# A change to a kernel

A Trainium2 kernel in raw Bass. Each change is traced through the code before it is run; then its result is given, and at the end why.

## The inputs

From the reference program:

~~~python
D_MODEL = 1024
BATCH = 1
SEQ = 512
DEPTH = 2
CTX_LEN = 256
GRID_W = 64
N_MIXERS = 3
EXPAND = 2
D_INNER = EXPAND * D_MODEL
EPS = 1e-6
DIFF_DH = 64
DIFF_VDH = 2 * DIFF_DH
DIFF_HEADS = D_INNER // DIFF_VDH
ATTN_QBLOCK = 128
ROPE_THETA = 10000.0
NA_DH = 64
NA_HEADS = D_INNER // NA_DH
NA_WIN_H = 8
NA_WIN_W = 16
NA_QCB = NA_WIN_W
NA_BAND = 2 * NA_WIN_W
NA_NCB = GRID_W // NA_QCB
MLSTM_HEADS = 4
MLSTM_DH = D_INNER // MLSTM_HEADS
MLSTM_CONV = 4
MLSTM_CONV_PAD = (2, 1)
QKV_BLOCK = 4
QKV_NBLK = D_INNER // QKV_BLOCK
MLSTM_CHUNK = 64
F32 = jnp.float32
CHUNK = 64
N_META = 16
PAD = 2 * CHUNK - N_META
LEAD = PAD + N_META
Q_BLOCK = 128
N_A_LAYERS = DEPTH // 2
N_B_LAYERS = DEPTH - N_A_LAYERS
NEG = -1e30
DN_HEADS = D_MODEL // 128
DN_DK = 128
DN_DV = 128
DN_KW = DN_HEADS * DN_DK
DN_VW = DN_HEADS * DN_DV
CONV_K = 4
MLA_HEADS = D_MODEL // 128
QK_NOPE = 128
QK_ROPE = 64
QK_DIM = QK_NOPE + QK_ROPE
V_HEAD = 128
MLA_VW = MLA_HEADS * V_HEAD
KV_RANK = D_MODEL // 4
def setup_inputs(seed=0):
    out = dict(first_inputs(seed))
    for name, value in second_inputs(seed + 1).items():
        if name != "x":
            out[name + "_2"] = value
    return out
def setup_inputs(seed=0):
    import zlib
    import numpy as np
    out = dict(_drawn_inputs(seed))
    spreads = {}
    factors = {'mod_b': 2.733,
     'norm_g': 8.0,
     'a_qn_g': 8.0,
     'a_kn_g': 8.0,
     'a_lam': 8.0,
     'a_subln_g': 8.0,
     'b_qn_g': 8.0,
     'b_kn_g': 8.0,
     'b_rpb': 8.0,
     'a_norm_2': 6.797,
     'a_o_gain_2': 8.0,
     'kv_norm_2': 8.0,
     'kv_latent_norm_2': 8.0,
     'k_gain_2': 8.0,
     'b_norm_2': 8.0,
     'b_q_latent_norm_2': 8.0,
     'b_q_gain_2': 8.0}
    for name, (base, spread) in spreads.items():
        noise = np.random.default_rng([zlib.crc32(name.encode()), seed]).standard_normal(out[name].shape)
        drawn = base * np.exp(spread * noise) if base else spread * noise
        out[name] = jnp.asarray(drawn.astype(out[name].dtype))
    for name, factor in factors.items():
        out[name] = (out[name] * factor).astype(out[name].dtype)
    return out
~~~

## The kernel

This version passes the check below. Parts that the changes do not touch are left out, as marked.

~~~python
from contextlib import ExitStack
import numpy as np
import concourse.bass as bass
from concourse import mybir
F32 = mybir.dt.float32
BF16 = mybir.dt.bfloat16
ALU = mybir.AluOpType
ACT = mybir.ActivationFunctionType
AX_X = mybir.AxisListType.X
P = 128
D = 1024
KD = D // P
# ... lines 13 to 284 left out
class DiffMixer:
# ... lines 286 to 387 left out
    def tensor(self, pe):
        nc, s = self.nc, self.s
        def project(x, a0, a1):
            b, t = x // NT, x % NT
            if a0 == 0:
                if t == 0:
                    pe.wait_ge(self.w_loaded[b % 2], 16 * (b // 2 + 1))
                if x >= 2:
                    pe.wait_ge(self.evac, x - 1)
            w = s.w[:, b % 2, :].rearrange("p (a n) -> p a n", a=KD)
            for a in range(a0, a1):
                ins = nc.tensor.matmul(s.psP[:, x % 2, :], s.uT[:, a, t * P:(t + 1) * P], w[:, a, :],
                                       start=(a == 0), stop=(a == KD - 1))
            if a1 == KD:
                ins.then_inc(self.done, 1)
# ... lines 403 to 485 left out
        for i, x, y in self.turns():
            if i == 0:
                pe.wait_ge(opening.late_rows, len(opening.late_place))
            if i is not None:
                scores(i)
            if x is not None:
                opening.tensor_before(pe, x)
                project(x, 0, 6)
            if y is not None:
                out_part(y, 0, 6)
            if i is not None:
# ... lines 497 to 499 left out
            if x is not None:
                project(x, 6, KD)
                opening.tensor_after(pe, x)
            if y is not None:
                out_part(y, 6, KD)
            if i is not None:
# ... lines 506 to 513 left out
    def scalar(self, act):
# ... lines 515 to 557 left out
        for i, x, y in self.turns():
# ... lines 559 to 565 left out
            if last is not None:
                squares(last)
            if i is not None:
                exponentials(i)
            if x is not None and x >= 2:
                copy_heads(x - 2)
            if i is not None:
# ... lines 573 to 618 left out
    def vector(self, dve):
# ... lines 620 to 651 left out
        def evacuate(x):
# ... lines 653 to 657 left out
            elif kind == "z":
# ... lines 659 to 714 left out
        for i, x, y in self.turns():
# ... lines 716 to 719 left out
            if i is None:
                opening.late_vector(dve, x)
            last = self.STEPS - 1 if y == 0 else (x - 1 if x else None)
            heads = last is not None and self.step(last)[1] in "kq"
            if i is not None:
# ... lines 725 to 727 left out
            if i is not None:
                weights(i)
            if last is not None:
# ... lines 731 to 1040 left out
class NearMixer:
# ... lines 1042 to 1147 left out
    def load(self, sp, b, n):
# ... lines 1149 to 1152 left out
        elif b:
# ... lines 1154 to 1205 left out
    def tensor(self, pe, order, table_out):
        nc, s, norm, H = self.nc, self.s, self.norm, self.H
        def project(m):
            j, a = divmod(m, 4)
            x, p = j // 7, self.ORDER[j % 7]
            g, kind, pr = self.step(x)
            b, first, _ = self.chunk(x)
            if a == 0:
                if j >= 4:
                    pe.wait_ge(self.parts, self.read(j - 4))
                if first and p in (1, 2, 3):
                    pe.wait_ge(self.w_in_sem[p - 1], 16 * (b + 1))
                if first and p in (6, 7, 4):
                    pe.wait_ge(self.ts, 4 * b + {6: 2, 7: 3, 4: 4}[p])
                if b == 0:
                    if p == 1:
                        pe.wait_ge(norm.dve_done, 2 * pr + 1)
                    elif p == 2:
                        pe.wait_ge(norm.act_done, 2 * pr + 1)
                    elif p in (6, 3, 7):
                        pe.wait_ge(norm.sums, 4 * pr + {6: 2, 3: 3, 7: 4}[p])
                    elif p == 4:
                        pe.wait_ge(norm.act_done, 2 * pr + 2)
            if p in (1, 2, 4, 7):
                k, t = {1: (a, 0), 2: (4 + a, 0), 4: (4 + a, 1), 7: (a, 1)}[p]
                tokens = s.uT[:, k, :].rearrange("p (i t n) -> p i t n", t=2, n=P)[:, :, t, :]
            else:
                tokens = s.us[:, {5: 0, 6: 1, 3: 2}[p], a, :, :]
            if p in (1, 2, 3, 7):
                k, c = {1: (a, 0), 2: (4 + a, 0), 3: (4 + a, 1), 7: (a, 1)}[p]
                w = s.w[:, k, H * c:H * (c + 1)]
            else:
                w = s.wt[:, {5: 0, 6: 1, 4: 2}[p], a, :]
            if kind == "z":
                lhsT, rhs = w[:, pr * P:(pr + 1) * P], tokens[:, 0:2, :]
                out = s.psP[:, j % 4, 0:H].rearrange("p (i n) -> p i n", n=P)
            else:
                lhsT, rhs, out = tokens[:, pr, :], w, s.psP[:, j % 4, 0:H]
            ins = nc.tensor.matmul(out, lhsT, rhs, start=(a == 0), stop=(a == 3))
            if a == 3:
                ins.then_inc(self.done, 1)
# ... lines 1247 to 1261 left out
        def products(m0, m1):
            for m in range(m0, m1):
                if m < self.PRODUCTS:
                    project(m)
# ... lines 1266 to 1438 left out
    def weight_sum(self, dve, b, n):
# ... lines 1440 to 1447 left out
        elif n == 2:
# ... lines 1449 to 1451 left out
        elif n == 3:
# ... lines 1453 to 1472 left out
    def add_part(self, dve, j):
# ... lines 1474 to 1488 left out
        elif p == 2:
            dve.wait_ge(self.parts, n + 1)
            nc.vector.tensor_tensor(c11, part, ps, ALU.add).then_inc(self.parts, 1)
        elif p == 6:
            nc.vector.tensor_tensor(part, part, ps, ALU.add).then_inc(self.parts, 1)
        elif p == 5:
            dve.wait_ge(self.parts, n + 3)
            nc.vector.tensor_tensor(c22, part, ps, ALU.add).then_inc(self.parts, 1)
        elif p == 3:
            dve.wait_ge(self.parts, n + 4)
            nc.vector.tensor_tensor(c12, c22, ps, ALU.add).then_inc(self.parts, 1)
        elif p == 7:
# ... lines 1501 to 1505 left out
    def add_parts(self, dve, i, early):
        for j in (self.early if early else self.late)[i]:
# ... lines 1508 to 1513 left out
            elif first and p in (2, 6):
# ... lines 1515 to 1520 left out
            elif n:
# ... lines 1522 to 1845 left out
                ins = nc.vector.tensor_scalar(s.uT[:, b, chunk_cols(t)], self.place(t, b), self.gcol[:, b:b + 1], None, ALU.mult)
            ve.done(ins, "uT%d" % t)
        normed(0)
        for t in range(1, CH):
            normed(t)
            evacuate(t - 1)
        evacuate(LT)
        dve.wait_ge(te.sem, te.at("taps"))
        ve.done(nc.vector.tensor_copy(s.cw[:, :, :, :].rearrange("p c h k -> p (c h k)"), s.ps[:, 4, 0:96]), "cw")
        dve.wait_ge(self.const_in, 16 * self.N_CONST)
        chain.mark(nc.vector.tensor_scalar(self.gain, self.gain, 0.5, None, ALU.mult))
        chain.mark(nc.vector.tensor_copy(s.neg[:, :], self.neg))
    def gates_T(self, pe):
        nc, s, ac, te = self.nc, self.s, self.ac, self.te
        pe.wait_ge(ac.sem, ac.at("gates"))
        pe.wait_ge(self.ve.sem, self.ve.at("memsets"))
        for t in range(CH):
            ins = nc.tensor.transpose(s.ps[0:chunk_len(t), 7, t * 16:(t + 1) * 16], self.gates[:, chunk_cols(t)],
                                      s.ident[0:16, 0:16])
        te.done(ins, "gates_T")
    def vector_gates(self, dve):
        nc, s, te, ac, ve, row, chain = self.nc, self.s, self.te, self.ac, self.ve, self.row, self.chain
        dve.wait_ge(te.sem, te.at("gates_T"))
        ve.done(nc.vector.tensor_tensor(row(TMP), self.ba_ps[:, 1], self.dtb.unsqueeze(2).to_broadcast([P, NH, CH]), ALU.add), "x")
        dve.wait_ge(ve.sem, ve.at("x"))
        chain.step(nc.vector.tensor_scalar(row(G), row(TMP), -1.0, None, ALU.mult))
        ve.done(nc.vector.tensor_tensor(row(G), row(G), row(TMP), ALU.min), "absx")
        dve.wait_ge(ac.sem, ac.at("exp_alog"))
        ve.done(nc.vector.tensor_scalar(row(G), row(G), 1.0, None, ALU.add), "onep")
        dve.wait_ge(ac.sem, ac.at("ln"))
        chain.step(nc.vector.scalar_tensor_tensor(row(G), row(TMP), 0.0, row(G), ALU.max, ALU.add))
        ve.done(nc.vector.scalar_tensor_tensor(row(G), row(G), -1.0, self.alog.unsqueeze(2).to_broadcast([P, NH, CH]),
                                               ALU.mult, ALU.mult), "gmul")
        dve.wait_ge(ve.sem, ve.at("gmul"))
        ve.done(nc.vector.tensor_scalar(s.sm[:, G, :, 0], s.sm[:, G, :, 0], self.valid, None, ALU.mult), "g")
        ve.done(nc.vector.tensor_scalar(row(BETA), row(BETA), 0.5, 0.5, ALU.mult, ALU.add), "beta")
    def scalar_gates(self, act):
        nc, ve, row = self.nc, self.ve, self.row
        ac = self.ac
        act.wait_ge(ve.sem, ve.at("x"))
        ac.done(nc.scalar.activation(row(BETA), self.ba_ps[:, 0], ACT.Tanh, scale=0.5), "beta_tanh")
        act.wait_ge(ve.sem, ve.at("absx"))
        ac.done(nc.scalar.activation(row(G), row(G), ACT.Exp), "exp_x")
        act.wait_ge(self.const_in, 16 * self.N_CONST)
        ac.done(nc.scalar.activation(self.alog, self.alog, ACT.Exp), "exp_alog")
        act.wait_ge(ve.sem, ve.at("onep"))
        ac.done(nc.scalar.activation(row(G), row(G), ACT.Ln), "ln")
    def gate_sums(self, pe):
        nc, s, ac, ve, te = self.nc, self.s, self.ac, self.ve, self.te
        pe.wait_ge(ve.sem, ve.at("g"))
        g = self.row(G).rearrange("p h t -> p (h t)")
        nc.tensor.matmul(s.ps[:, 6, 0:NH * CH], s.masks[:, 0, :], g, start=True, stop=True)
        te.done(nc.tensor.matmul(s.ps[:, 6, NH * CH:2 * NH * CH], s.masks[:, LEVELS + 1, :], g, start=True, stop=True), "sums")
    def vector_decays(self, dve):
        nc, s, te, ac, ve, row, chain = self.nc, self.s, self.te, self.ac, self.ve, self.row, self.chain
        dve.wait_ge(te.sem, te.at("sums"))
        ve.done(nc.vector.tensor_copy(row(GC), self.sums_ps[:, 0]), "gc")
        dve.wait_ge(ve.sem, ve.at("gc"))
        ve.done(nc.vector.tensor_tensor(row(GL), self.sums_ps[:, 1], row(GC), ALU.subtract), "gdec")
        dve.wait_ge(ac.sem, ac.at("egl"))
        chain.mark(nc.vector.memset(row(QUARTER), 0.25))
        chain.mark(nc.vector.tensor_scalar(row(NBETA), row(BETA), -1.0, None, ALU.mult))
        chain.mark(nc.vector.tensor_scalar(row(NGC), row(GC), -1.0, None, ALU.mult))
        chain.mark(nc.vector.tensor_scalar(row(EG), row(EG), 0.5, None, ALU.mult))
        chain.mark(nc.vector.memset(s.ps[:, 6, 0:2 * CH], 0.0))
        chain.settle()
        ve.done(nc.vector.tensor_scalar(row(EDEC), row(EDEC), 0.5, None, ALU.mult), "facs")
    def scalar_decays(self, act):
        nc, ve, row = self.nc, self.ve, self.row
        ac = self.ac
        act.wait_ge(ve.sem, ve.at("gdec"))
        ac.done(nc.scalar.activation(row(EG), row(GC), ACT.Exp), "eg")
        ac.done(nc.scalar.activation(row(EDEC), row(GL), ACT.Exp), "edec")
        ac.done(nc.scalar.activation(row(EGL), self.sums_ps[:, 1], ACT.Exp), "egl")
    def gates_done(self, pe):
        pe.wait_ge(self.ve.sem, self.ve.at("facs"))
def load_head(sp, dst, w, h, w_in):
    for i in range(4):
        cols = slice((h + i * NH) * P, (h + i * NH + 1) * P)
        sp.dma_start(dst[:, :, i, :], w[:, cols].rearrange("(a p) n -> p a n", p=P)).then_inc(w_in[h % 2], 16)
# ... lines 1926 to 1931 stand in the diff
    def __init__(self, nc, sem, s, a, h2, h3, w_in, prepare):
        self.nc, self.s, self.a, self.h2, self.h3, self.w_in = nc, s, a, h2, h3, w_in
        self.prepare = prepare
        names = ("z", "z_copied", "conv", "conv_tanh", "silu", "gate_tanh", "gated_z")
        (self.z, self.zc, self.cn, self.ct, self.si, self.gt, self.gz) = (sem("dh_" + n) for n in names)
        names = ("squares", "square_sums", "sums_eps", "rstd", "factors", "log_decays", "decays", "kk",
                 "system", "kq", "attention", "keys_T", "keys_scaled", "values_T", "values_scaled", "first_level",
                 "first_inverse_T", "first_inverse", "first_copied")
        (self.sq, self.sm, self.se, self.rs, self.fa, self.gr, self.dm, self.kk, self.lt, self.kq, self.at,
         self.tk, self.kd, self.tv, self.vb, self.b1, self.x1, self.x1T, self.x1c) = (sem("df_" + n) for n in names)
        names = ("level", "bx", "bx_copied", "x", "xT", "x_subtracted", "xT_subtracted", "u0", "u0_scaled", "wT",
                 "wT_copied")
        (self.bt, self.bx, self.bc, self.xx, self.xt, self.xs, self.xts, self.u0, self.u0s, self.wd,
         self.wdc) = (sem("ds_" + n) for n in names)
        names = ("state_products", "u", "outputs", "state", "outputs_copied", "squares", "rstd_order", "rstd", "scaled",
                 "scaled_T", "gated")
        (self.ws, self.us, self.oo, self.st, self.oc, self.os, self.cr, self.cs, self.y, self.yT,
         self.fin) = (sem("dc_" + n) for n in names)
        self.wo_in, self.pm, self.pa, self.stored = (sem("do_" + n) for n in ("w_in", "part", "added", "stored"))
        self.parts = [(n, t, 0, NH - 2) for t in range(1, CH) for n in range(2)]
        self.rest = [(n, 0, 0, NH) for n in range(2)] + [(n, t, NH - 2, NH) for t in range(1, CH) for n in range(2)]
        self.OPEN = 7
        self.begun = [(k, e) for e in range(NH - 1) for k in range(2)] + [(k, NH - 2) for k in range(2, self.OPEN)]
        self.main = slice(N_META, TOK)
        self.first = slice(0, N_META)
    def turns(self):
        return range(-2, NH + 1)
    def heads(self, i):
        return [h if 0 <= h < NH else None for h in (i, i + 1, i + 2, i - 1)]
    def part_at(self, i, g):
        q = {1: 0, 3: 1, 4: 2, 5: 3, 7: 4, 9: 5, 10: 6, 11: 7}
        return q.get(g) if i == NH - 1 else None
    def level(self, g):
        return 2 + g // 2
    def out_bank(self, q):
        k = q - len(self.parts)
        return 4 + q % 3 if k < 0 else k % self.OPEN
    def chunks(self, l):
        return range(int(2 ** (l - 1) >= N_META), CH)
    def place(self, main, first, t):
        ps = self.s.ps
        return ps[0:N_META, first[0], first[1]:first[1] + N_META] if t == 0 else ps[:, main, (t - 1) * P:t * P]
    def sync(self, sp):
        s, w = self.s, self.a["a_w_in_2"][0]
        for h in range(2, NH):
            sp.wait_ge(self.z, 8 * (h - 1))
            load_head(sp, s.w[h % 2], w, h, self.w_in)
        w_out = self.a["a_w_out_2"][0].rearrange("(h p) n -> p h n", p=P)
        for n in range(2):
            sp.wait_ge(self.z, 8 * (NH - 1 + n))
            sp.dma_start(s.wo[n], w_out[:, :, n * BANK:(n + 1) * BANK]).then_inc(self.wo_in, 16)
        for k, (n, t, _, _) in enumerate(self.rest):
            sp.wait_ge(self.pa, len(self.parts) + k + 1)
            cols, r = slice(n * BANK, (n + 1) * BANK), chunk_cols(t)
            sp.dma_start(self.h3[r, cols], s.rows[0:chunk_len(t), t, cols]).then_inc(self.stored, 16)
# ... lines 1987 to 1997 stand in the diff
                    pe.wait_ge(self.zc, 6 * h0 + x0 + 1)
# ... lines 1999 to 2008 stand in the diff
            pe.wait_ge(self.sq, 2 * h + 2)
            if h:
                pe.wait_ge(self.x1c, h)
            if h >= 2:
                pe.wait_ge(self.u0s, h - 1)
            for r in range(2):
                for t in range(CH):
                    ins = nc.tensor.matmul(ps[0:chunk_len(t), 6, r * CH + t:r * CH + t + 1], s.sq[:, r, chunk_cols(t)],
                                           s.masks[:, LEVELS + 1, 0:1], start=True, stop=True)
            ins.then_inc(self.sm, 1)
        def log_decays(h):
            pe.wait_ge(self.se, h + 1)
            for t in range(CH):
                n = chunk_len(t)
                out = self.place(5, (6, P), t)
                nc.tensor.matmul(out, s.ident16[0:n, 0:n], s.neg[0:n, 0:n], start=True, stop=False)
                ins = nc.tensor.matmul(out, s.sm[0:n, G, h, t:t + 1].to_broadcast([n, n]), s.masks[0:n, 0, 0:n],
                                       start=False, stop=True)
            ins.then_inc(self.gr, 1)
        def key_products(h):
            pe.wait_ge(self.dm, h + 1)
            for t in range(CH):
                k = s.ck[:, h % 2, chunk_cols(t)]
                ins = nc.tensor.matmul(self.place(5, (6, P), t), k, k, start=True, stop=True)
            ins.then_inc(self.kk, 1)
        def query_products(h):
            pe.wait_ge(self.lt, h + 1)
            for t in range(CH):
                ins = nc.tensor.matmul(self.place(5, (6, P), t), s.ck[:, h % 2, chunk_cols(t)], s.cq[:, h % 4, chunk_cols(t)],
                                       start=True, stop=True)
            ins.then_inc(self.kq, 1)
        def token_rows(src, done):
            for t in range(CH):
                n = chunk_len(t)
                out = ps[0:N_META, 6, P:2 * P] if t == 0 else ps[:, 5, (t - 1) * P:t * P]
                ins = nc.tensor.transpose(out, src[:, chunk_cols(t)], s.ident[:, :])
            ins.then_inc(done, 1)
        def keys_T(h):
            pe.wait_ge(self.at, h + 1)
            token_rows(s.ck[:, h % 2, :], self.tk)
        def values_T(h):
            pe.wait_ge(self.kd, h + 1)
            pe.wait_ge(self.si, 3 * h + 3)
            token_rows(s.cv[:, h % 2, :], self.tv)
        def first_inverse(h):
            pe.wait_ge(self.vb, h + 1)
            pe.wait_ge(self.x1, h + 1)
            for t in range(CH):
                n = chunk_len(t)
                ins = nc.tensor.transpose(self.place(5, (6, P), t), s.XT[0:n, h % 2, chunk_cols(t)], s.ident[0:n, 0:n])
            ins.then_inc(self.x1T, 1)
        fold = {0: sums, 1: log_decays, 2: key_products, 4: query_products, 6: keys_T, 8: values_T, 10: first_inverse}
        def level_products(h, l):
            pe.wait_ge(self.bt, 6 * h + l - 1)
            if l == 2:
                pe.wait_ge(self.x1c, h + 1)
                if h:
                    pe.wait_ge(self.xts, 6 * h)
            else:
                pe.wait_ge(self.xs, 5 * h + l - 2)
                pe.wait_ge(self.xts, 6 * h + l - 2)
            for t in self.chunks(l):
                n, cols = chunk_len(t), chunk_cols(t)
                ins = nc.tensor.matmul(self.place(0, (3, 0), t), s.BT[0:n, cols], s.X[0:n, h % 2, cols], start=True, stop=True)
            ins.then_inc(self.bx, 1)
        def inverse_products(h, l):
            pe.wait_ge(self.bc, 6 * h + l - 1)
            if l == 2 and h:
                pe.wait_ge(self.wdc, h)
                pe.wait_ge(self.u0s, h)
            def x_product(t):
                n, cols = chunk_len(t), chunk_cols(t)
                return nc.tensor.matmul(self.place(1, (3, 16), t), s.XT[0:n, h % 2, cols], s.BX[0:n, cols],
                                        start=True, stop=True)
            def xT_product(t):
                n, cols = chunk_len(t), chunk_cols(t)
                return nc.tensor.matmul(self.place(2, (3, 32), t), s.BX[0:n, cols], s.XT[0:n, h % 2, cols],
                                        start=True, stop=True)
            if self.chunks(l)[0] == 0:
                x_product(0)
# ... lines 2089 to 2108 left out
                ins = nc.tensor.matmul(ps[:, 1, (t - 1) * P:t * P], s.kbe[:, h % 2, (t - 1) * P:t * P],
                                       s.XT[:, h % 2, chunk_cols(t)], start=True, stop=True)
            ins.then_inc(self.wd, 1)
        def scan(h, kind, t):
            n, j = chunk_len(t), CH * h + t
            rows = slice(0, n)
            if kind == "w":
                pe.wait_ge(self.oc, j)
                if t == 1:
                    pe.wait_ge(self.wdc, h + 1)
                nc.tensor.matmul(ps[:, 7, 0:P], s.wdT[:, (t - 1) * P:t * P], s.state[:, :], start=True, stop=True
                                 ).then_inc(self.ws, 1)
                return
            if t == 0:
                pe.wait_ge(self.u0s, h + 1)
                if h:
                    pe.wait_ge(self.fin, CH * h)
                u = s.u0[0:n, 0:P]
            else:
                pe.wait_ge(self.us, LT * h + t)
                if t >= 2:
                    pe.wait_ge(self.fin, CH * h + t - 1)
                u = s.u[:, t % 2, :]
                nc.tensor.matmul(ps[:, 7, P:2 * P], s.cq[:, h % 4, chunk_cols(t)], s.state[:, :], start=True, stop=True)
            if t < LT:
                nc.tensor.matmul(ps[:, 7, 2 * P:3 * P], s.kd[rows, h % 3, t * P:(t + 1) * P], u, start=True, stop=True)
            nc.tensor.matmul(ps[rows, 7, 0:P], s.attT[rows, h % 3, chunk_cols(t)], u, start=True, stop=True
                             ).then_inc(self.oo, 1)
        def gated_T(h, t):
            n, j = chunk_len(t), CH * h + t
            pe.wait_ge(self.y, j + 1)
            pe.wait_ge(self.oc, CH * h + min(t + 2, CH))
            if t == 4:
                pe.wait_ge(self.fin, j)
            nc.tensor.transpose(ps[:, 7, 3 * P:3 * P + n], s.y[0:n, t % 2, :], s.ident[0:n, 0:n]).then_inc(self.yT, 1)
        def begin_rest(j):
            k, e = self.begun[j]
            n, t, e0, _ = self.rest[k]
            if j == 0:
                pe.wait_ge(self.wdc, NH)
                pe.wait_ge(self.u0s, NH)
                pe.wait_ge(self.bc, 6 * NH)
                pe.wait_ge(self.xts, 6 * NH)
                pe.wait_ge(self.pa, len(self.parts))
            nc.tensor.matmul(ps[0:chunk_len(t), self.out_bank(len(self.parts) + k), :], s.yT[:, e, chunk_cols(t)],
                             s.wo[n][:, e, :], start=(e == e0), stop=False)
        def end_rest(k):
            n, t, e0, e1 = self.rest[k]
            if k >= self.OPEN:
                pe.wait_ge(self.pa, len(self.parts) + k - self.OPEN + 1)
            for e in range(e0 if k >= self.OPEN else e1 - 1, e1):
                ins = nc.tensor.matmul(ps[0:chunk_len(t), self.out_bank(len(self.parts) + k), :], s.yT[:, e, chunk_cols(t)],
                                       s.wo[n][:, e, :], start=(e == e0), stop=(e == e1 - 1))
            ins.then_inc(self.pm, 1)
        def out_products(k, n, t, e0, e1):
            b = self.out_bank(k)
            if k >= 3:
                pe.wait_ge(self.pa, k - 2)
            elif k == 0:
                pe.wait_ge(self.wo_in, 32)
                pe.wait_ge(self.gz, 2 * NH)
            else:
                pe.wait_ge(self.x1c, NH)
            m = chunk_len(t)
            for e in range(e0, e1):
                ins = nc.tensor.matmul(ps[0:m, b, :], s.yT[:, e, chunk_cols(t)], s.wo[n][:, e, :], start=(e == e0),
                                       stop=(e == e1 - 1))
            ins.then_inc(self.pm, 1)
        for i in self.turns():
            hs, hf, hp, hc = self.heads(i)
            for g in range(self.SLOTS):
                if hs is not None:
                    (inverse_products if g % 2 else level_products)(hs, self.level(g))
                if hc is not None:
                    if g in self.GATED_T:
                        gated_T(hc, self.GATED_T[g])
                    if g in self.SCAN:
                        scan(hc, *self.SCAN[g])
                    if hc == NH - 1:
                        for j in range(2 * g, min(2 * g + 2, len(self.begun))):
# ... lines 2189 to 2195 stand in the diff
                    if hp == 0 and self.PIECE[g] == 3:
                        self.prepare.gate_sums(pe)
                q = self.part_at(i, g)
                if q is not None:
                    out_products(q, *self.parts[q])
            if hs is not None:
                solved_products(hs)
        pe.wait_ge(self.fin, CH * NH)
        for k in range(len(self.rest)):
            end_rest(k)
    def scalar(self, act):
        nc, s = self.nc, self.s
        ps = s.ps
        half = TOK // 2
        def copy_piece(h, x):
            i, part = divmod(x, 2)
            act.wait_ge(self.z, 8 * h + x + 1)
            if i < 3:
                if h:
                    act.wait_ge(self.cn, 12 * (h - 1) + 4 * (i + 1))
                nc.scalar.copy(s.zp[:, i, 3 + part * half:3 + (part + 1) * half], ps[:, 4, 0:half]).then_inc(self.zc, 1)
            else:
                if h:
                    act.wait_ge(self.gz, 2 * (h - 1) + part + 1)
                nc.scalar.activation(s.thg[:, part * half:(part + 1) * half], ps[:, 4, 0:half], ACT.Tanh, scale=0.5
                                     ).then_inc(self.gt, 1)
        def tanh(h, i):
            act.wait_ge(self.cn, 12 * h + 4 * (i + 1))
            if 3 * h + i:
                act.wait_ge(self.si, 3 * h + i)
            nc.scalar.activation(s.th[:, :], s.ct[:, (3 * h + i) % 2, :], ACT.Tanh, scale=0.5).then_inc(self.ct, 1)
        def squares(h, r):
            act.wait_ge(self.si, 3 * h + r + 1)
            if h:
                act.wait_ge(self.sm, h)
            x = s.cq[:, h % 4, :] if r == 0 else s.ck[:, h % 2, :]
            nc.scalar.activation(s.sq[:, r, :], x, ACT.Square, scale=0.5).then_inc(self.sq, 1)
        def decays(h):
            act.wait_ge(self.gr, h + 1)
            if h:
                act.wait_ge(self.at, h)
            for t in range(CH):
                n = chunk_len(t)
                ins = nc.scalar.activation(s.dm[0:n, chunk_cols(t)], self.place_of(t), ACT.Exp, bias=s.sm[0:n, NGC, h, t:t + 1])
            ins.then_inc(self.dm, 1)
        def copy_first(h):
            act.wait_ge(self.x1T, h + 1)
            if h >= 2:
                act.wait_ge(self.bx, 6 * (h - 1))
            nc.scalar.copy(s.X[0:N_META, h % 2, self.first], self.place_of(0))
            nc.scalar.copy(s.X[:, h % 2, self.main], ps[:, 5, :]).then_inc(self.x1c, 1)
        def copy_level(h, l):
            act.wait_ge(self.bx, 6 * h + l - 1)
            if 6 * h + l > 2:
                act.wait_ge(self.xt, 6 * h + l - 2)
            if self.chunks(l)[0] == 0:
                nc.scalar.copy(s.BX[0:N_META, self.first], ps[0:N_META, 3, 0:N_META])
            nc.scalar.copy(s.BX[:, self.main], ps[:, 0, :]).then_inc(self.bc, 1)
        def copy_wT(h):
            act.wait_ge(self.wd, h + 1)
            if h:
                act.wait_ge(self.ws, LT * h)
            nc.scalar.copy(s.wdT[:, :], ps[:, 1, :]).then_inc(self.wdc, 1)
        def out_squares(h, t):
            n, j = chunk_len(t), CH * h + t
            act.wait_ge(self.oc, j + 1)
            if j:
                act.wait_ge(self.os, j)
            if j >= 2:
                act.wait_ge(self.cs, j - 1)
            nc.scalar.activation(s.dump[0:n], s.o[0:n, t % 2, :], ACT.Square, scale=s.fac[0:n, h % 4, FS_ROW, t:t + 1],
                                 accum_out=s.tiny[0:n, 64 + j % 2:65 + j % 2]).then_inc(self.os, 1)
        for i in self.turns():
            hs, hf, hp, hc = self.heads(i)
            for g in range(self.SLOTS):
                if hs is not None and g % 2 == 0:
                    copy_level(hs, self.level(g))
                if hc is not None and g in self.SCAN and self.SCAN[g][0] == "o":
                    out_squares(hc, self.SCAN[g][1])
                if hf is not None:
                    if g == 1:
                        decays(hf)
# ... lines 2278 to 2289 stand in the diff
                        squares(hp, g - 8)
            if hs is not None:
                copy_wT(hs)
    def place_of(self, t):
        return self.place(5, (6, P), t)
    def gpsimd(self, pool):
        nc, s = self.nc, self.s
        def rstd(h):
            rs = s.tiny[:, 10:20]
            pool.wait_ge(self.se, h + 1)
            if h:
                pool.wait_ge(self.fa, 5 * h)
            nc.gpsimd.tensor_tensor(rs, s.tiny[:, 0:10], s.half[:, :], ALU.pow).then_inc(self.rs, 1)
        def out_rstd(h, t):
            n, j = chunk_len(t), CH * h + t
            x = s.tiny[0:n, 68 + j % 2:69 + j % 2]
            pool.wait_ge(self.os, j + 1)
            if j >= 2:
                pool.wait_ge(self.y, j - 1)
            nc.gpsimd.tensor_tensor(x, s.tiny[0:n, 64 + j % 2:65 + j % 2], s.eps[0:n, 0:1], ALU.add).then_inc(self.cr, 1)
            pool.wait_ge(self.cr, 2 * j + 1)
            nc.gpsimd.tensor_tensor(x, x, s.half[0:n, 0:1], ALU.pow).then_inc(self.cr, 1)
            pool.wait_ge(self.cr, 2 * j + 2)
            nc.gpsimd.tensor_tensor(x, x, s.fac[0:n, h % 4, FQ_ROW, t:t + 1], ALU.mult).then_inc(self.cs, 1)
        for i in self.turns():
            hs, hf, hp, hc = self.heads(i)
            for g in range(self.SLOTS):
                if hc is not None and g in self.SCAN and self.SCAN[g][0] == "o":
                    out_rstd(hc, self.SCAN[g][1])
                if hf is not None and g == 0:
                    rstd(hf)
    def vector(self, dve):
        nc, s = self.nc, self.s
        ps = s.ps
        half = TOK // 2
        main, first = self.main, self.first
        by_chunk = lambda x: x.rearrange("p (t d) -> p t d", d=P)
        mask = lambda l: s.masks[:, l:l + 1, :].to_broadcast([P, LT, P])
        def conv(h, i, k):
            out = s.ct[:, (3 * h + i) % 2, :]
            j = 12 * h + 4 * i + 3 - k
            if k == 3:
                dve.wait_ge(self.zc, 6 * h + 2 * i + 2)
                if 3 * h + i >= 2:
                    dve.wait_ge(self.si, 3 * h + i - 1)
                nc.vector.tensor_scalar(out, s.zp[:, i, 3:3 + TOK], s.cw[:, i, h, 3:4], None, ALU.mult).then_inc(self.cn, 1)
            else:
                dve.wait_ge(self.cn, j)
                nc.vector.scalar_tensor_tensor(out, s.zp[:, i, k:k + TOK], s.cw[:, i, h, k:k + 1], out, ALU.mult,
                                               ALU.add).then_inc(self.cn, 1)
        def silu(h, i):
            out = (s.cq[:, h % 4, :], s.ck[:, h % 2, :], s.cv[:, h % 2, :])[i]
            dve.wait_ge(self.ct, 3 * h + i + 1)
            if i == 0 and h >= 4:
                dve.wait_ge(self.oo, CH * (h - 3))
            if i == 1 and h >= 2:
                dve.wait_ge(self.tk, h - 1)
            if i == 2 and h >= 2:
                dve.wait_ge(self.tv, h - 1)
            nc.vector.scalar_tensor_tensor(out, s.th[:, :], 1.0, s.ct[:, (3 * h + i) % 2, :], ALU.add, ALU.mult
                                           ).then_inc(self.si, 1)
        def gate(h, part):
            dve.wait_ge(self.gt, 2 * h + part + 1)
            cols = slice(part * half, (part + 1) * half)
            nc.vector.scalar_tensor_tensor(s.yT[:, h, cols], s.thg[:, cols], 1.0, ps[:, 4, 0:half], ALU.add, ALU.mult
                                           ).then_inc(self.gz, 1)
        def sums(h):
            dve.wait_ge(self.sm, h + 1)
            if h:
                dve.wait_ge(self.rs, h)
                dve.wait_ge(self.fa, 5 * h)
            nc.vector.tensor_scalar(s.tiny[:, 0:10], ps[:, 6, 0:10], EPS, None, ALU.add).then_inc(self.se, 1)
        def factors(h):
            f = s.fac[:, h % 4, :, :]
            rq, rk, k2 = s.tiny[:, 10:15], s.tiny[:, 15:20], s.tiny[:, 5:10]
            dve.wait_ge(self.rs, h + 1)
            if h >= 4:
                dve.wait_ge(self.y, CH * (h - 3))
                dve.wait_ge(self.cs, CH * (h - 3))
            nc.vector.tensor_tensor(f[:, 0:4, :], s.sm[:, 0:4, h, :], rk.unsqueeze(1).to_broadcast([P, 4, CH]), ALU.mult
# ... lines 2370 to 2387 left out
        def first_level(h):
            dve.wait_ge(self.lt, h + 1)
            nc.vector.tensor_tensor(s.B1[0:N_META, first], s.LT[0:N_META, h % 2, first], s.masks[0:N_META, 1, 0:N_META], ALU.mult)
            nc.vector.tensor_tensor(by_chunk(s.B1[:, main]), by_chunk(s.LT[:, h % 2, main]), mask(1), ALU.mult
                                    ).then_inc(self.b1, 1)
        def first_inverse(h):
            dve.wait_ge(self.b1, h + 1)
# ... lines 2395 to 2490 left out
        for i in self.turns():
            hs, hf, hp, hc = self.heads(i)
            for g in range(self.SLOTS):
                if hp is not None and g == self.SLOTS - 1:
                    gate(hp, 0)
                if hs is not None:
                    if g % 2:
                        inverse(hs, self.level(g))
                    elif g < self.SLOTS - 2:
                        level(hs, self.level(g) + 1)
                if hc is not None:
# ... lines 2502 to 2507 left out
                if hf is not None:
# ... lines 2509 to 2516 left out
                if hp == 0 and g == 3:
                    self.prepare.vector_gates(dve)
                if hp == 0 and g == 7:
                    self.prepare.vector_decays(dve)
                if hp is not None:
                    for at, x in ((4, 0), (6, 1), (10, 2)):
                        if g in (at, at + 1):
                            for k in (3, 2) if g == at else (1, 0):
                                conv(hp, x, k)
                    if g in (6, 8):
                        silu(hp, (g - 6) // 2)
                q = self.part_at(i, g)
                if q is not None:
                    out_add(q, *self.parts[q][0:2])
            if hf is not None:
                level(hf, 2)
            if hs is not None:
# ... lines 2534 to 2536 left out
def delta_layer(nc, sem, s, a, h2, h3, w_in, ahead):
    prepare = DeltaPrepare(nc, sem, s, a, h2, w_in, ahead)
    mixer = DeltaMixer(nc, sem, s, a, h2, h3, w_in, prepare)
    with nc.Block() as block:
        @block.sync
        def _(sp):
            prepare.sync(sp)
            mixer.sync(sp)
        @block.tensor
        def _(pe):
            prepare.tensor(pe)
            mixer.tensor(pe)
        @block.scalar
        def _(act):
            prepare.scalar(act)
            mixer.scalar(act)
        @block.gpsimd
        def _(pool):
            prepare.gpsimd(pool)
            mixer.gpsimd(pool)
        @block.vector
        def _(dve):
            prepare.vector(dve)
# ... lines 2560 to 2628 left out
class LatentMixer:
# ... lines 2630 to 2695 left out
    def gate_products(self, pe, i):
# ... lines 2697 to 2701 left out
        elif i == 6:
            pe.wait_ge(ve.sem, ve.at("qpT%d" % (LT - 1)))
        elif i == 7:
# ... lines 2705 to 3119 left out
class LatentAttention:
# ... lines 3121 to 3153 left out
    def tensor(self, pe):
# ... lines 3155 to 3157 left out
        def scores(u):
            h, t = units[u]
            if self.prior[u] is not None:
# ... lines 3161 to 3192 left out
        def project(i, h):
            n, t = self.out_tiles[i]
            if h == 0:
                if t == 0:
                    pe.wait_ge(self.mixer.wo_in[n], 16)
                if i >= 4:
                    pe.wait_ge(self.added, i - 3)
            if i < 2 and h >= NH - 2:
                pe.wait_ge(self.y_done, h + 1)
            ins = nc.tensor.matmul(s.ps[:, (i + 1) % 4, :], self.yT[:, h, t * P:(t + 1) * P], s.wo[n][:, h, :],
                                   start=(h == 0), stop=(h == NH - 1))
            if h == NH - 1:
                ins.then_inc(self.mm, 1)
# ... lines 3206 to 3217 left out
        for h in range(NH - 1):
            project(0, h)
        for piece in range(4):
            values(NH - 1, piece)
        for h in range(NH - 1):
            project(1, h)
        project(0, NH - 1)
        project(1, NH - 1)
        for i in range(2, len(self.out_tiles)):
            for h in range(NH):
                project(i, h)
# ... lines 3229 to 3346 left out
def program(nc, a, upto=4):
    with ExitStack() as top:
# ... lines 3349 to 3351 left out
        h2 = a.get("h2") or nc.dram_tensor("h2", (N_LAT, D), F32, kind="Internal").ap()
# ... lines 3353 to 3408 left out
~~~

## The check

Each version is built for the chip and then run in the instruction-level simulator with its race detector on. The run must end, and the outputs must be finite and agree with the reference within bounds. A version can fail by a data race, a semaphore race, a deadlock, NaN or inf, wrong values, a read of memory that it has not written, or a refusal by the build. The simulator fills memory that was never written with NaN and refuses most reads of bytes that still belong to an earlier tile.

## Change 1, to the kernel above

~~~diff
--- before.py
+++ after.py
@@ -1926,6 +1926,7 @@
 class DeltaMixer:
     SLOTS = 2 * (LEVELS - 1)
     PIECE = {1: 0, 3: 1, 4: 2, 5: 3, 7: 4, 9: 5, 10: 6, 11: 7}
+    SPLIT = 7
     SCAN = {0: ("o", 0), 1: ("w", 1), 2: ("o", 1), 3: ("w", 2), 4: ("o", 2), 5: ("w", 3), 6: ("o", 3), 7: ("w", 4),
             8: ("o", 4)}
     GATED_T = {3: 0, 5: 1, 7: 2, 9: 3, 10: 4}
@@ -1987,11 +1988,11 @@
     def tensor(self, pe):
         nc, s = self.nc, self.s
         ps = s.ps
-        def project(h, x):
+        def project(h, x, b0=0, b1=KD):
             i, half = divmod(x, 2)
             if x == 0:
                 pe.wait_ge(self.w_in[h % 2], 64 * (h // 2 + 1))
-            if 8 * h + x:
+            if b0 == 0 and 8 * h + x:
                 before = 8 * h + x - 1
                 h0, x0 = divmod(before, 8)
                 if x0 < 6:
@@ -1999,10 +2000,11 @@
                 else:
                     pe.wait_ge(self.gz, 2 * h0 + x0 - 5)
             n = TOK // 2
-            for b in range(KD):
+            for b in range(b0, b1):
                 ins = nc.tensor.matmul(ps[:, 4, 0:n], s.w[h % 2][:, b, i, :], s.uT[:, b, half * n:(half + 1) * n],
                                        start=(b == 0), stop=(b == KD - 1))
-            ins.then_inc(self.z, 1)
+            if b1 == KD:
+                ins.then_inc(self.z, 1)
         def sums(h):
             if h == 0:
                 self.prepare.gates_done(pe)
@@ -2189,7 +2191,11 @@
                             begin_rest(j)
                 if hf is not None and g in fold:
                     fold[g](hf)
-                if hp is not None and g in self.PIECE:
+                if hp is not None and g == self.SPLIT:
+                    project(hp, self.PIECE[g], 0, KD // 2)
+                elif hp is not None and g == self.SPLIT + 1:
+                    project(hp, self.PIECE[g - 1], KD // 2, KD)
+                elif hp is not None and g in self.PIECE:
                     project(hp, self.PIECE[g])
                     if hp == 0 and self.PIECE[g] == 0:
                         self.prepare.gates_T(pe)
@@ -2278,12 +2284,14 @@
                     if g == 10:
                         copy_first(hf)
                 if hp is not None:
-                    if g in self.PIECE:
+                    if g == self.SPLIT + 1:
+                        copy_piece(hp, self.PIECE[g - 1])
+                    elif g in self.PIECE and g != self.SPLIT:
                         copy_piece(hp, self.PIECE[g])
                         if hp == 0 and self.PIECE[g] == 2:
                             self.prepare.scalar_gates(act)
-                        if hp == 0 and self.PIECE[g] == 4:
-                            self.prepare.scalar_decays(act)
+                    if hp == 0 and g == self.SPLIT:
+                        self.prepare.scalar_decays(act)
                     if g in (5, 7, 11):
                         tanh(hp, (5, 7, 11).index(g))
                     if g in (8, 9):
~~~

### Trace

1. The diff, hunk by hunk.
- H1: adds the class constant `SPLIT = 7` to `DeltaMixer`. It is an index into the slots; no memory is touched.
- H2: `project(h, x, b0=0, b1=KD)` in the PE stream. The bank 4 reuse wait (`zc` or `gz`) now needs `b0 == 0`.
- H3: the loop becomes `range(b0, b1)`, still writing `ps[:, 4, 0:n]` from `s.w[h % 2]` and `s.uT`. `z` rises only if `b1 == KD`.
- H4: at slot 7 PE runs b 0..3 of piece 4, and at slot 8 it runs b 4..7. Other slots keep the old branch with `gates_T` and, at piece 3, `gate_sums`.
- H5: on ACT, `copy_piece(hp, 4)` moves from slot 7 to slot 8. `scalar_decays` stays at slot 7 under its own condition.

2. Slot numbers. `SLOTS = 2 * (LEVELS - 1)`. Waits such as `6 * h + l - 1` with l starting at 2 give six levels, 2..7, so LEVELS is 7 and SLOTS is 12. This agrees with key 11 in `PIECE`. Slots 7 and 8 both exist. `PIECE[7]` is 4, and 8 is not a key, so no other piece collides with the second half. In H4 the branch for slot 8 reads `self.PIECE[g - 1]` = 4. Each turn therefore issues pieces 0, 1, 2, 3, 4a, 4b, 5, 6, 7 at slots 1, 3, 4, 5, 7, 8, 9, 10, 11.

3. Flags and the sum. Piece 4 is i=2, half=0. The first call runs b=0,1,2,3 with `start` at b=0 and no stop. The second runs b=4..7 with `start` false and stop at b=7. All eight terms are present once. `KD` is 8 from `D // P`, so `KD // 2` is 4. For every other x the defaults give b 0..7, as before.

4. Is the group in bank 4 disturbed while open? The Trainium skill on PSUM says `first_mm` clears the bits of the whole 2 KiB bank on the written quadrants, so any start or transpose into bank 4 between the halves would spoil the partial sum of b=0..3. What PE issues after 4a is as follows.
- Rest of slot 7: `part_at(i, 7)` is non-None only for i == NH-1, where hp = NH+1 is out of range. So it never meets a split.
- Slot 8: `level_products` writes `place(0, (3, 0), t)` for t from 1, bank 0. `gated_T` has no key 8. `scan` ("o", 4) writes bank 7.
- `begin_rest` can reach bank 4 (`k % self.OPEN`), but only when hc == NH-1, thus i == NH, where hp is None.
- `fold[8]` is `values_T`, whose `token_rows` writes banks 6 and 5.
Nothing touches bank 4, so the bits left by b=0..3 survive until b=4.

5. Do ACT or DVE touch bank 4 during the longer open interval? The mixer's readers in the printed lines are `copy_piece` and `gate`. For h=0, x=4, 4a waits `zc` >= 6*0+3+1 = 4, meaning pieces 0..3 are copied. For h=3 it waits `zc` >= 22, again all copies through that head's piece 3. The gate of the previous head was settled at piece 0: before = 8h-1, x0=7, `gz` >= 2(h-1)+2. The next reader is copy 4, which waits `z` >= 8h+5. That increment is attached to the b=7 matmul. 4b skips the reuse wait, but the bank has no reader since 4a: ACT cannot pass that `z` wait. In `vector_decays` DVE memsets bank 6, a different bank.

6. The count of `z`. 4a gives no increment; 4b gives one. Per head there are still 8. `sp.wait_ge(self.z, 8 * (h - 1))` for head 2 means 8, all of head 0, including the b=4..7 reads of `s.w[0]`. Had the increment come at 4a, the reload would matter only at piece 7, and it does not come there anyway. `w_in` is waited at x == 0, and both halves follow it in the queue.

7. ACT order. Slot 7 for hp: formerly copy 4, `scalar_decays` (head 0), `tanh(hp, 1)`. Now it is `scalar_decays`, then tanh. Slot 8: `copy_level(hs, 6)`, `out_squares(hc, 4)`, copy 4, `squares(hp, 0)`. The `zc` order remains 0,1,2,3,4,5, since copy 5 is at slot 9. The condition `g in self.PIECE and g != self.SPLIT` retains `scalar_gates` at piece 2, slot 4.

8. Does some ACT access lose an order that the `z` wait at slot 7 gave it for free?
- `scalar_decays` waits `gdec`; DVE gives it after `te.at("sums")` and `gc`, so the sums in bank 6 and `GC`, `GL` are complete. At i=-2 hf is None and PE issues no fold into bank 6.
- `tanh(hp, 1)` waits `cn` >= 12h+8 and `si` >= 3h+1, covering the source `ct` and the old `th`.
- `copy_level(hs, 6)` overwrites `BX`. It waits `bx` >= 6h+5 and `xt` >= 6h+4. The fourth is the transposed product of l=5, issued at slot 7. The wait itself names that reader.
- `out_squares` waits `oc`, `os`, `cs` itself.
Each has its own wait.

9. Does the later `z` close a cycle? PE at slot 8 reaches 4b after `level_products`, `scan` and `values_T`. ACT reaches copy 4 after `copy_level(hs, 6)` (needs `bx` from slot 8, before 4b) and `out_squares(hc, 4)` (needs `oc`, from a DVE step after the `oo` of `scan`, also before 4b).
`values_T(hf)` waits `kd` and `si`. The DVE slot of the scaled keys is in lines left out. It cannot lie past DVE's `inverse` at slot 9, since that needs PE work behind `values_T` and the earlier version would already stop. What DVE needs from ACT by its slot 8 in printed lines includes `zc` for pieces 0..3 (`conv` 0 and 1), `ct` from slots 5 and 7 for `silu(hp, 0)` and `silu(hp, 1)`, and for head 0 `exp_alog` and `ln` from slot 4 and `egl` from slot 7. All precede copy 4. POOL's `out_rstd` needs `os`, issued before copy 4 in slot 8. No cycle appears.

10. Consumers of piece 4. PE piece 5 at slot 9 waits `zc` >= 6h+5, which copy 4 in ACT slot 8 provides. `conv(hp, 2, 3)` is at DVE slot 10 and waits `zc` >= 6h+6, pieces 4 and 5. Copy 4 overwrites `zp[:, 2]` after `cn` >= 12h, as before, so the previous head's taps are done. `squares(hp, 0)` now follows copy 4 in one slot; it needs `si` >= 3h+1 from DVE slot 6 and `sm` >= h from PE slot 0. Neither depends on copy 4.

11. Head 0, turn i=-2: only hp is set. PE slot 7 is 4a, slot 8 is 4b directly. DVE slot 7 runs `vector_decays`, waiting `egl`, which ACT gives in slot 7 without needing `z` of piece 4. Last hp = NH-1 at i=NH-3 behaves like a middle turn, with hf and hs set.

12. Weighing. No fault was found. The riskiest new access is the accumulation of b=4..7 into bank 4 after other PE work. It is closed by the destinations in slot 8 (banks 0, 5, 6, 7) and by `if b1 == KD:` before `ins.then_inc(self.z, 1)`, which holds ACT off the open group. The residual doubt is the DVE schedule in the lines left out. The forecast is a pass.

Verdict before the run: it passes the check (chance of passing: 95 in 100).

### Result

The version passed the check. It also gave the right result on a Trainium2 chip.

## Why change 1 passed

A near version deadlocked:

~~~text
DeadlockException: Deadlock detected!
simulate(): machine quiescent with 50 timeline(s) still parked — deadlock:
  core 0 I-16031: parked on SemWait { wait: SyncWait { sync_type: semaphore, id: 119, ant_name: Some("dh_z"), wait_mode: sem_ge_imm, wait_value: Some(8), wait_reg: None }, receive_overhead_ns: 0 }
  core 0 I-16237: parked on SemWait { wait: SyncWait { sync_type: semaphore, id: 120, ant_name: Some("dh_z_copied"), wait_mode: sem_ge_imm, wait_value: Some(5), wait_reg: None }, receive_overhead_ns: 29 }
[cut]
~~~

From that version to this one:

~~~diff
--- before.py
+++ after.py
@@ -2291,5 +2291,5 @@
                         if hp == 0 and self.PIECE[g] == 2:
                             self.prepare.scalar_gates(act)
-                    if hp == 0 and g == self.SPLIT + 1:
+                    if hp == 0 and g == self.SPLIT:
                         self.prepare.scalar_decays(act)
                     if g in (5, 7, 11):
~~~

Head 0 in turn -2 was the fragile place. On DVE at slot 7, `self.prepare.vector_decays(dve)` stands before the `conv(hp, 1, ...)` taps k=1 and k=0, and it waits `ac.at("egl")`. On ACT at slot 7, `tanh(0, 1)` waits `cn` >= 8, which only those taps complete. So ACT must issue `scalar_decays` before that tanh. The line `if hp == 0 and g == self.SPLIT:` does so, although `copy_piece` moved to slot 8.

The near version had `g == self.SPLIT + 1`. ACT then stops at the tanh in slot 7, DVE stops for `egl`, and neither reaches slot 8. PE can still finish both halves of piece 4, raising `z` to 5, and piece 5 waits `zc` >= 0 + 4 + 1 = 5 for a copy that ACT never issues. That matches the message's `dh_z_copied` with value 5. The parked `dh_z` >= 8 is likely the SP load for head 2. The printed part of the message does not show the tanh and `egl` waits; they follow from the code, as does the rule: each engine issues in program order. The skill's PSUM page supports the split group: no start touches bank 4 between the halves.

The trace in hindsight. The forecast was right. Steps 7, 9 and 11 decided it: step 7 fixed the order "`scalar_decays`, then tanh", step 9 placed `egl` in slot 7, and step 11 noted that it comes "without needing `z` of piece 4". The nearer hazard, `tanh(0, 1)` waiting for `cn` >= 8 behind `vector_decays`, was not spelled out. Steps 4 and 5 kept bank 4 safe; 22 for h=3 recounts correctly. Step 9 leaned on left-out DVE lines for the `kd` producer; the pass settles that no deadlock arises there in the simulated run. The right result on a Trainium2 chip is stated separately.

To carry over. When one slot's work on an engine is moved later, place any hand-off that stood beside it before the next wait on that engine, and check whether the partner engine produces that wait's count only after receiving the hand-off.
